# A change to a kernel

A Trainium2 kernel in raw Bass. Each change is traced through the code before it is run; then its result is given, and at the end why.

## The inputs

From the reference program:

~~~python
D_MODEL = 2048
BATCH = 1
SEQ = 256
DEPTH = 1
LRU_WIDTH = D_MODEL
LRU_BLOCKS = 16
LRU_BLOCK_DIM = LRU_WIDTH // LRU_BLOCKS
LRU_C = 8.0
CONV_WIDTH = 4
CONV_LEFT = 2
N_HEADS = 16
N_KV_HEADS = 4
HEAD_DIM = 128
GROUP = N_HEADS // N_KV_HEADS
ATTN_WIDTH = N_HEADS * HEAD_DIM
KV_WIDTH = N_KV_HEADS * HEAD_DIM
WINDOW = 128
BLOCK = 128
ROPE_THETA = 500000.0
ROT_DIM = HEAD_DIM // 4
NORM_EPS = 1e-6
IN_SPLITS = (LRU_WIDTH, LRU_WIDTH, ATTN_WIDTH, KV_WIDTH, KV_WIDTH, ATTN_WIDTH, D_MODEL, D_MODEL)
IN_WIDTH = sum(IN_SPLITS)
DEPTH_2 = 2
MIX_WIDTH = D_MODEL
A_HEAD_DIM = 64
A_WIDTH = 3 * D_MODEL // 8
A_Q_HEADS = A_WIDTH // A_HEAD_DIM
A_KV_HEADS = A_Q_HEADS // 3
A_GROUP = A_Q_HEADS // A_KV_HEADS
A_KV_WIDTH = A_KV_HEADS * A_HEAD_DIM
ATTN_BLOCK = 128
ROT_DIM_2 = A_HEAD_DIM // 4
B_WIDTH = D_MODEL // 4
B_CONV_WIDTH = 31
C_HEAD_DIM = 128
C_HEADS = (MIX_WIDTH - A_WIDTH - B_WIDTH) // C_HEAD_DIM
C_WIDTH = C_HEADS * C_HEAD_DIM
C_CONV_WIDTH = 4
CHUNK = 64
def setup_inputs(seed=0):
    out = dict(first_inputs(seed))
    for name, value in second_inputs(seed + 1).items():
        if name != "x":
            out[name + "_2"] = value
    return out
def setup_inputs(seed=0):
    import zlib
    import numpy as np
    out = dict(_drawn_inputs(seed))
    spreads = {}
    factors = {'lru_b_r': 8.0,
     'lru_b_i': 8.0,
     'attn_sink': 8.0,
     'norm_post_w': 3.465,
     'norm_w_2': 4.269,
     'q_norm_w_2': 8.0,
     'k_norm_w_2': 8.0,
     'sinks_2': 5.041,
     'b_conv_b_2': 7.038,
     'b_ln_w_2': 8.0,
     'b_ln_b_2': 8.0,
     'b_pw_b_2': 8.0,
     'c_onorm_w_2': 7.333}
    for name, (base, spread) in spreads.items():
        noise = np.random.default_rng([zlib.crc32(name.encode()), seed]).standard_normal(out[name].shape)
        drawn = base * np.exp(spread * noise) if base else spread * noise
        out[name] = __import__('jax').numpy.asarray(drawn.astype(out[name].dtype))
    for name, factor in factors.items():
        out[name] = (out[name] * factor).astype(out[name].dtype)
    return out
~~~

## The kernel

This version passes the check below. Parts that the changes do not touch are left out, as marked.

~~~python
import math
from collections import namedtuple
from contextlib import ExitStack, contextmanager
import numpy as np
import concourse.bass as bass
from concourse import mybir
F32 = mybir.dt.float32
F32R = mybir.dt.float32r
I32 = mybir.dt.int32
ACT = mybir.ActivationFunctionType
ALU = mybir.AluOpType
AX_X = mybir.AxisListType.X
P = 128
D = 2048
T = 256
KT = D // P
# ... lines 17 to 22 left out
V_COLS, V_STEP, V_ROWS = 268, 272, 7
# ... lines 24 to 26 left out
LRU_PASSES = KT // 2
# ... lines 28 to 34 left out
SLOT_LRU, SLOT_K, SLOT_V, SLOT_ATT = 0, 32, 36, 40
# ... lines 36 to 45 left out
    cols, parts, at = {}, [], 0
    def put(name, a):
        nonlocal at
        a = np.asarray(a, np.float32).reshape(P, -1)
        cols[name] = (at, a.shape[1])
        parts.append(a)
        at += a.shape[1]
# ... lines 53 to 93 left out
def phase(nc, name, sems, late=(), closing=None):
    with ExitStack() as stack:
# ... lines 96 to 100 left out
        with nc.Block() as block:
            @block.sync
            def _(sp):
                if closing is not None:
# ... lines 105 to 124 left out
    at, n = CONST_COLS[name]
# ... lines 126 to 151 left out
    at = [X0]
    def put(name, shape, dt=F32):
        t = nc.alloc_sbuf_tensor_at(name, shape, dt, offset=at[0])
        at[0] += 4 * math.prod(shape[1:])
        at[0] += -at[0] % 32
        return t
    def goto(offset):
        here = at[0]
        at[0] = offset
# ... lines 161 to 167 left out
def round_chunk(act, k, s, since, c):
    act.wait_ge(s.xscaled, since.xscaled + c + 1)
    act.activation(k.xn_hi[:, chunk(c)], k.x_whole[:, chunk(c)], ACT.Copy).then_inc(s.chunked, 1)
def split_chunk(dve, k, s, since, c):
    dve.wait_ge(s.chunked, since.chunked + c + 1)
    dve.tensor_tensor(k.xn_lo[:, chunk(c)], k.x_whole[:, chunk(c)], k.xn_hi[:, chunk(c)].bitcast(F32), ALU.subtract).then_inc(s.normed, 1)
# ... lines 174 to 177 left out
        ins = pe.matmul(k.aux[0][:, P * m:P * m + P], k.root[:, m:m + 1].to_broadcast([P, P]), k.ident[:], start=True, stop=True)
    ins.then_inc(s.spread, 1)
class Ring:
    def __init__(self, k, s, first, ready, last):
        self.k, self.s, self.first, self.ready, self.last = k, s, first, ready, last
        self.loaded = (s.loaded0, s.loaded1, s.loaded2, s.loaded3, s.loaded4)
    def place(self, n):
        return (self.first + n) % SLOTS
    def count(self, n):
        return self.first + n + 1
    def load(self, sp, n):
        if n < self.ready or n >= self.last:
            return
        if self.count(n) > SLOTS:
            sp.wait_ge(self.s.used, self.count(n) - SLOTS)
        sp.dma_start(self.k.w_raw[:, self.place(n)], self.k.w[self.first + n]).then_inc(self.loaded[self.place(n)], 16)
    def round(self, act, n):
        if n < self.ready or n >= self.last:
            return
        act.wait_ge(self.loaded[self.place(n)], 16 * ((self.first + n) // SLOTS + 1))
        act.activation(self.k.w_hi[:, self.place(n)], self.k.w_raw[:, self.place(n)], ACT.Copy).then_inc(self.s.rounded, 1)
    def residual(self, dve, n):
        if n < self.ready or n >= self.last:
            return
        at = self.place(n)
        dve.wait_ge(self.s.rounded, self.count(n))
        dve.tensor_tensor(self.k.w_lo[:, at], self.k.w_raw[:, at], self.k.w_hi[:, at].bitcast(F32), ALU.subtract)\
           .then_inc(self.s.split, 1)
    def residual_part(self, dve, n, part):
        if n < self.ready or n >= self.last:
            return
        at = self.place(n)
# ... lines 210 to 212 left out
        ins = dve.tensor_tensor(self.k.w_lo[:, at, here], self.k.w_raw[:, at, here], self.k.w_hi[:, at, here].bitcast(F32), ALU.subtract)
        if part == 3:
            ins.then_inc(self.s.split, 1)
    def await_slot(self, pe, n):
        pe.wait_ge(self.s.split, self.count(n))
    def features(self, pe, n, out, x_hi, x_lo, each=None, whole=True):
        w_hi, w_lo = (w[:, self.place(n)].rearrange("p (k f) -> p k f", k=KT) for w in (self.k.w_hi, self.k.w_lo))
        if whole:
            self.await_slot(pe, n)
        for kk in range(KT):
            if each is not None:
# ... lines 224 to 229 stand in the diff
        self.await_slot(pe, n)
        for kk in range(4):
            row = 4 * quarter + kk
            for m in range(2):
                t = slice(P * m, P * m + P)
                for j, (x, w) in enumerate(((x_hi, w_hi), (x_hi, w_lo), (x_lo, w_hi))):
                    ins = pe.matmul(outs[m], x[:, row, t], w[:, kk], start=row == 0 and j == 0, stop=row == KT - 1 and j == 2)
        ins.then_inc(self.s.used, 1)
    def last_tokens(self, pe, n, outs, x_hi, x_lo, first_half):
        w_hi, w_lo = (w[:, self.place(n)].rearrange("p (k f) -> p k f", k=4) for w in (self.k.w_hi, self.k.w_lo))
        self.await_slot(pe, n)
        for m in range(2):
            t = slice(P * m, P * m + P)
            for kk in range(4):
                row = KT - 4 + kk
                for j, (x, w) in enumerate(((x_hi, w_hi), (x_hi, w_lo), (x_lo, w_hi))):
                    ins = pe.matmul(outs[m], x[:, row, t], w[:, kk], start=False, stop=row == KT - 1 and j == 2)
            ins.then_inc(self.s.used if m else first_half, 1)
    def values_and_gates(self, pe, n, part, outs, x_hi, x_lo):
        w_hi, w_lo = (w[:, self.place(n), 0:V_ROWS * V_STEP].rearrange("p (k f) -> p k f", k=V_ROWS) for w in (self.k.w_hi, self.k.w_lo))
        self.await_slot(pe, n)
        for kk in range(V_ROWS):
            row = V_ROWS * part + kk
            for m in range(2):
                t = slice(P * m, P * m + P)
                for j, (x, w) in enumerate(((x_hi, w_hi), (x_hi, w_lo), (x_lo, w_hi))):
                    ins = pe.matmul(outs[m], x[:, row, t], w[:, kk, 0:V_COLS], start=row == 0 and j == 0, stop=False)
        ins.then_inc(self.s.used, 1)
# ... lines 258 to 272 left out
B1_SEMS = ("loaded0 loaded1 loaded2 loaded3 loaded4 rounded split used "
           "p1_in ident_in consts_in x0 x1 x2 x3 eps squared averaged rooted first0 first1 first2 first_rounded first_split second_rounded second_split scaled ascaled turned xrounded xsplit "
           "weights0 weights1 gated cleared chain exped ucopied conv gsig zcopied gates taken decay dsteps rounded_y ydone "
           "counted rotary_in rchain rlooked mask_in sink_in sinkready "
           "kcopied kroped kturned keyed vcopied qcopied roped qturned qevac scored0 scored1 soft0 soft1 "
           "exped0 exped1 flipped0 flipped1 fcopied0 fcopied1 mixed0 mixed1 yout0 yout1 yrounded0 yrounded1 ylo silued "
           "mlsig pa masig pb pbsum mturned mrounded msplit "
           "fin fchain flooked xt_in post_in w2_in out_half osq ow osum orstd oroot")
def first_parts(k, t, s):
    nc = k.nc
    z, aux = k.z, k.aux
    put, goto = k.put, k.goto
    ring = Ring(k, s, 0, 0, SLOTS_1 + AHEAD)
# ... lines 286 to 292 left out
    gate_r, gate_i, decay, tau = (put(n, [P, 2, 2, T]) for n in ("gate_r", "gate_i", "decay", "tau"))
# ... lines 294 to 296 left out
    S = [put(f"S{p}", [P, 2, 2, T]) for p in range(2)]
    keys = put("keys", [P, 4, T])
    gate = put("gate", [P, 4, T])
# ... lines 300 to 338 left out
    mixed, yout, yrounded = (s.mixed0, s.mixed1), (s.yout0, s.yout1), (s.yrounded0, s.yrounded1)
# ... lines 340 to 342 left out
    def tile(n):
        return z[n][:, 0:T]
    def pair(c):
        return (z[2 * (c % 2)][:, 0:Q], z[2 * (c % 2) + 1][:, 0:Q])
    def both(bank):
        return bank[:, 0:2 * T].rearrange("p (b t) -> p b t", b=2)
# ... lines 349 to 352 left out
    def sync(sp):
# ... lines 354 to 370 left out
        for n in range(3, SLOTS_1 + AHEAD):
            if n >= SLOTS:
                ring.load(sp, n)
            if n % 4 == 3 and n < 28:
                i = n // 4 + 1
                if i >= 2:
                    sp.wait_ge(s.gates, i - 1)
# ... lines 378 to 386 left out
            if n == SLOT_OUT + 4:
                sp.wait_ge(s.used, SLOT_OUT)
# ... lines 389 to 393 left out
    def gpsimd(pool):
        pool.memset(k.eps[:], NORM_EPS).then_inc(s.eps, 1)
        pool.iota(pos_1[:], [[P, 2], [0, ROT_1]], base=0, channel_multiplier=1).then_inc(s.counted, 1)
        for i in range(LRU_PASSES):
            for b in range(2):
                pool.wait_ge(s.taken, 8 * i + 8)
                u = u_all[:, 2 * i + b:2 * i + b + 1].to_broadcast([P, 2, T])
                pool.tensor_tensor(gate_i[:, b], gate_i[:, b], u, ALU.mult).then_inc(s.gated, 1)
    def scalar(act):
# ... lines 403 to 412 left out
        def round_quarter(q):
            act.wait_ge(quarter[q], 16)
            here = slice(Q * q, Q * q + Q)
            act.activation(k.w_hi[:, 0, here], k.w_raw[:, 0, here], ACT.Copy).then_inc(s.first_rounded if q < 3 else s.rounded, 1)
# ... lines 417 to 420 left out
        def round_x(c):
            for j in range(4 * c, 4 * c + 4):
                act.wait_ge(s.turned, j + 1)
                act.activation(k.xn_hi[:, j], aux[j % 4][:, 0:T], ACT.Copy, scale=col(P1_NORM, j)).then_inc(s.xrounded, 1)
# ... lines 425 to 433 left out
        for q in range(4):
            here = slice(Q * q, Q * q + Q)
            act.activation(k.w_hi[:, 1, here], k.w_raw[:, 1, here], ACT.Copy).then_inc(s.second_rounded if q < 3 else s.rounded, 1)
        ring.round(act, 2)
        def gate_inputs(i):
            act.wait_ge(s.used, 4 * i + 4)
            if i:
                act.wait_ge(s.zcopied, 2 * i)
            for b in range(2):
                act.activation(gsig[:, b], tile(2 + b), ACT.Sigmoid).then_inc(s.gsig, 1)
        def gates(i):
            if i:
                act.wait_ge(s.dsteps, 8 * i)
            act.wait_ge(s.gates, i + 1)
            for b in range(2):
                for d in range(2):
                    act.activation(gate_r[:, b, d], aux[2 * b + d][:, 0:T], ACT.Sigmoid,
                                   bias=col(P1_BR, 16 * d + 2 * i + b)).then_inc(s.taken, 1)
                    act.activation(gate_i[:, b, d], aux[2 * b + d][:, T:2 * T], ACT.Sigmoid,
                                   bias=col(P1_BI, 16 * d + 2 * i + b)).then_inc(s.taken, 1)
        def tanhs(i):
            act.wait_ge(s.taken, 8 * i + 8)
            if i == 0:
                act.wait_ge(s.chain, SOFTPLUS_STEPS)
            for b in range(2):
                for d in range(2):
                    n = 16 * d + 2 * i + b
                    act.activation(tau[:, b, d], gate_r[:, b, d], ACT.Tanh, scale=scale_t[:, n:n + 1])\
                       .then_inc(s.decay, 1)
        def exps_lru(i):
            for b in range(2):
                for d in range(2):
                    n = 16 * d + 2 * i + b
                    act.activation(decay[:, b, d], gate_r[:, b, d], ACT.Exp, scale=scale_a[:, n:n + 1])\
                       .then_inc(s.decay, 1)
            act.wait_ge(s.decay, 9 * i + 8)
            act.activation(tau[:], tau[:], ACT.Sqrt).then_inc(s.decay, 1)
        def input_copy(i, b):
            act.wait_ge(s.used, 4 * i + b + 1)
# ... lines 473 to 477 left out
        def round_y(i):
            act.wait_ge(s.dsteps, 8 * i + 8)
            act.activation(k.y_hi[:, 2 * i:2 * i + 2], y[:], ACT.Copy).then_inc(s.rounded_y, 1)
        for i in range(LRU_PASSES + 1):
            n = 4 * i
            if i:
                gate_inputs(i - 1)
                gates(i - 1)
# ... lines 486 to 489 left out
            if i < LRU_PASSES:
# ... lines 491 to 508 left out
        act.wait_ge(s.used, SLOT_K + 4)
# ... lines 510 to 526 left out
            act.activation(small[p][:, 4], small[p][:, 2], ACT.Exp).then_inc(exped[p], 1)
        def copy_weights(c, p):
            act.wait_ge(flipped[p], c + 1)
            for h in range(2):
                act.activation(S[p][:, h], both(aux[2 * p + h]), ACT.Copy).then_inc(fcopied[p], 1)
        def round_yb(c, p):
# ... lines 533 to 542 stand in the diff
                exps(c, 1)
            ring.round(act, n + 4)
            if c >= 0:
                copy_weights(c, 0)
                silu(c, 3)
            ring.round(act, n + 5)
# ... lines 549 to 554 left out
        for c in range(4):
            n = SLOT_ATT + 8 * c
            if c == 0:
                act.wait_ge(s.used, SLOT_V + 4)
# ... lines 559 to 561 left out
            act.wait_ge(s.used, n + 4)
# ... lines 563 to 576 left out
        def sigmoids(out, first, c, sem):
            act.wait_ge(s.used, first + 4 * c + 4)
# ... lines 579 to 592 left out
        def round_merged(c):
            for j in range(4 * c, 4 * c + 4):
                act.wait_ge(s.mturned, j + 1)
                act.activation(k.xn_hi[:, j], aux[j % 4][:, 0:T], ACT.Copy).then_inc(s.mrounded, 1)
# ... lines 597 to 608 left out
        def squares_out(c):
            if c < 3:
                act.wait_ge(s.used, SLOT_OUT + 4 * c + 4)
            after(act, s.osq, 2 * c)
            for m in range(2):
                if c == 3 and m == 0:
                    act.wait_ge(s.out_half, 1)
                elif c == 3:
                    act.wait_ge(s.used, SLOT_OUT + 16)
# ... lines 618 to 632 left out
    def vector(dve):
        dve.memset(padded[:], 0.0).then_inc(s.cleared, 1)
        dve.wait_ge(s.squared, 4)
        dve.tensor_reduce(k.mean[:], k.squares[:, :, 0:2], AX_X, ALU.add).then_inc(s.averaged, 1)
# ... lines 637 to 642 left out
        def split_quarter(q):
# ... lines 644 to 648 left out
            dve.tensor_tensor(k.w_lo[:, 0, here], k.w_raw[:, 0, here], k.w_hi[:, 0, here].bitcast(F32), ALU.subtract)\
               .then_inc(s.first_split if q < 3 else s.split, 1)
        def split_x(c):
            for j in range(4 * c, 4 * c + 4):
                dve.wait_ge(s.xrounded, j + 1)
                dve.scalar_tensor_tensor(out=k.xn_lo[:, j], in0=aux[j % 4][:, 0:T], scalar=col(P1_NORM, j),
                                         in1=k.xn_hi[:, j].bitcast(F32), op0=ALU.mult, op1=ALU.subtract).then_inc(s.xsplit, 1)
# ... lines 656 to 667 left out
        for q in range(4):
# ... lines 669 to 673 left out
            dve.tensor_tensor(k.w_lo[:, 1, here], k.w_raw[:, 1, here], k.w_hi[:, 1, here].bitcast(F32), ALU.subtract)\
# ... lines 675 to 689 left out
        def open_gates(i):
            dve.wait_ge(s.gsig, 2 * i + 2)
            for b in range(2):
                dve.tensor_tensor(g_all[:, b], tile(2 + b), gsig[:, b], ALU.mult).then_inc(s.zcopied, 1)
        def scan(i):
            def step(n):
                dve.wait_ge(s.dsteps, 8 * i + n)
            dve.wait_ge(s.decay, 9 * i + 9)
            dve.scalar_tensor_tensor(out=tau[:], in0=decay[:], scalar=1.0, in1=tau[:], op0=ALU.add,
                                     op1=ALU.mult).then_inc(s.dsteps, 1)
            step(1)
            dve.wait_ge(s.gated, 2 * i + 2)
            dve.tensor_tensor(tau[:], tau[:], gate_i[:], ALU.mult).then_inc(s.dsteps, 1)
            step(2)
            for b in range(2):
                dve.tensor_tensor_scan(gate_r[:, b, 0], decay[:, b, 0], tau[:, b, 0], 0.0, ALU.mult,
                                       ALU.add).then_inc(s.dsteps, 1)
                dve.tensor_tensor_scan(gate_r[:, b, 1, ::-1], decay[:, b, 1, ::-1], tau[:, b, 1, ::-1], 0.0,
                                       ALU.mult, ALU.add).then_inc(s.dsteps, 1)
        def outputs_lru(i):
            dve.wait_ge(s.dsteps, 8 * i + 6)
            dve.tensor_tensor(gate_r[:, :, 0], gate_r[:, :, 0], gate_r[:, :, 1], ALU.add).then_inc(s.dsteps, 1)
            dve.wait_ge(s.zcopied, 2 * i + 2)
            dve.wait_ge(s.dsteps, 8 * i + 7)
            dve.tensor_tensor(y[:], gate_r[:, :, 0], g_all[:], ALU.mult).then_inc(s.dsteps, 1)
        def split_y(i):
            dve.wait_ge(s.rounded_y, i + 1)
            dve.tensor_tensor(k.y_lo[:, 2 * i:2 * i + 2], y[:], k.y_hi[:, 2 * i:2 * i + 2].bitcast(F32),
                              ALU.subtract).then_inc(s.ydone, 1)
        for i in range(LRU_PASSES + 1):
# ... lines 720 to 728 left out
            if i < LRU_PASSES:
# ... lines 730 to 733 left out
            if i == 2:
                rlink = chain(dve, s.rchain)
                dve.wait_ge(s.counted, 1)
# ... lines 737 to 765 left out
            dve.wait_ge(sem, base + 3)
            dve.tensor_tensor(q[:, :, 0:32], a, b, ALU.add).then_inc(sem, 1)
        dve.wait_ge(s.rlooked, 3)
        for m in range(2):
            dve.wait_ge(s.kcopied, m + 1)
            rotate(m, s.kroped, 4 * m)
        for w in range(4):
# ... lines 773 to 778 stand in the diff
                dve.scalar_tensor_tensor(out=S[p][:, h], in0=both(aux[2 * p + h]), scalar=HEAD_DIM_1 ** -0.5,
                                         in1=mask[:], op0=ALU.mult, op1=ALU.add).then_inc(soft[p], 1)
            dve.wait_ge(soft[p], M * c + 2)
            m = small[p]
            dve.tensor_reduce(m[:, 0], S[p][:].rearrange("p h b t -> p (h b) t"), AX_X, ALU.max).then_inc(soft[p], 1)
            dve.wait_ge(soft[p], M * c + 3)
# ... lines 785 to 802 left out
        def open_heads(c, p):
            dve.wait_ge(mixed[p], c + 1)
            dve.wait_ge(s.silued, 4 * c + 2 * p + 2)
            dve.tensor_tensor(y_now[p][:], both(aux[2 * p]), gate[:, 2 * p:2 * p + 2], ALU.mult).then_inc(yout[p], 1)
# ... lines 807 to 826 left out
                split_yb(c, 1)
        for c in range(4):
            n = SLOT_ATT + 8 * c
            finish_chunk(c - 1, n)
            for m in range(2):
                dve.wait_ge(s.qcopied, 2 * c + m + 1)
# ... lines 833 to 842 stand in the diff
                ring.residual(dve, n + 3 + w)
        for c in range(1, 4):
            residuals(SLOT_ML + 4 * c)
        dve.wait_ge(s.mlsig, 8)
        def gate_a(c):
            dve.wait_ge(s.used, SLOT_PA + 4 * c + 4)
# ... lines 849 to 857 left out
        def gate_b(c):
            dve.wait_ge(s.used, SLOT_PB + 4 * c + 4)
# ... lines 860 to 864 left out
        def split_merged(c):
            for j in range(4 * c, 4 * c + 4):
                dve.wait_ge(s.mrounded, j + 1)
                dve.tensor_tensor(k.xn_lo[:, j], aux[j % 4][:, 0:T], k.xn_hi[:, j].bitcast(F32), ALU.subtract)\
# ... lines 869 to 906 left out
        dve.tensor_reduce(oss_sum[:], oss[:], AX_X, ALU.add).then_inc(s.osum, 1)
        dve.wait_ge(s.orstd, 1)
        dve.reciprocal(k.post_root[:], k.post_root[:]).then_inc(s.oroot, 1)
    def tensor(pe):
# ... lines 911 to 930 left out
        def gates(i):
            pe.wait_ge(s.conv, 8 * i + 8)
            pe.wait_ge(s.weights1 if i % 2 else s.weights0, 16 * (i // 2 + 1))
            if i:
                pe.wait_ge(s.taken, 8 * i)
# ... lines 936 to 940 left out
            ins.then_inc(s.gates, 1)
# ... lines 942 to 946 left out
        for i in range(LRU_PASSES):
            for b in range(2):
                if i:
                    pe.wait_ge(s.ucopied, 2 * (i - 1) + b + 1)
                    ring.features(pe, 4 * i + b, tile(b), k.xn_hi, k.xn_lo)
                else:
                    ring.features(pe, b, tile(b), k.xn_hi, k.xn_lo, (first_rows, second_rows)[b], False)
            for b in range(2):
                if i:
                    pe.wait_ge(s.zcopied, 2 * (i - 1) + b + 1)
                ring.features(pe, 4 * i + 2 + b, tile(2 + b), k.xn_hi, k.xn_lo)
            gates(i)
        pe.wait_ge(s.ucopied, 2 * LRU_PASSES)
        for w in range(4):
            ring.tokens(pe, SLOT_K + w, w, pair(0), k.xn_hi, k.xn_lo)
# ... lines 962 to 970 left out
        pe.wait_ge(s.zcopied, 2 * LRU_PASSES)
        for w in range(4):
            ring.tokens(pe, SLOT_V + w, w, pair(1), k.xn_hi, k.xn_lo)
            if w == 1:
                pe.wait_ge(s.taken, 8 * LRU_PASSES)
# ... lines 976 to 1009 left out
        for c in range(4):
            n = SLOT_ATT + 8 * c
            pe.wait_ge(s.kcopied, 2)
            if c:
                pe.wait_ge(s.qcopied, 2 * c)
            for w in range(4):
                ring.tokens(pe, n + w, w, pair(0), k.xn_hi, k.xn_lo)
                finish_chunk(c - 1, w)
            for j in range(4):
# ... lines 1019 to 1026 stand in the diff
                    else:
                        pe.wait_ge(s.keyed, 2)
                    turn_heads(s.qturned, s.roped, 8 * c)
                if j == 1:
                    if c:
                        pe.wait_ge(yout[0], c)
                    scores(c, 0)
                if j == 2:
# ... lines 1035 to 1041 stand in the diff
                if c == 0 and w == 0:
                    pe.wait_ge(s.qcopied, 8)
                ring.tokens(pe, SLOT_ML + 4 * c + w, w, pair(c), k.xn_hi, k.xn_lo)
                if c == 0:
                    finish_chunk(3, w)
        pe.wait_ge(s.ydone, LRU_PASSES)
# ... lines 1048 to 1054 left out
        for c in range(4):
# ... lines 1056 to 1059 left out
            for w in range(4):
                ring.tokens(pe, SLOT_MA + 4 * c + w, w, pair(c), k.xn_hi, k.xn_lo)
        def turn_merged(c):
            for j in range(4 * c, 4 * c + 4):
                jj = j - 4 * c
                if c == 0:
                    pe.wait_ge(yout[jj // 2], 4)
# ... lines 1067 to 1082 left out
        for c in range(4):
# ... lines 1084 to 1087 left out
            for w in range(4):
                if c == 0:
                    pe.wait_ge(s.msplit, 4 * w + 4)
                if c < 3 or w < 3:
                    ring.tokens(pe, SLOT_OUT + 4 * c + w, w, pair(c), k.xn_hi, k.xn_lo)
                else:
                    ring.last_tokens(pe, SLOTS_1 - 1, pair(3), k.xn_hi, k.xn_lo, s.out_half)
# ... lines 1095 to 1098 left out
LAYER_SEMS = (
    "loaded0 loaded1 loaded2 loaded3 loaded4 rounded split used "
    "p2_in narrow_in tables_in "
    "joined turned xsplit squared_x averaged rooted spread rowed whole xscaled chunked normed gscaled "
# ... lines 1103 to 1106 left out
    "rounded12 split12 bg zcopied rows_in negexp gexped gchain sums scalars scexps "
    "copied conv silued squared summed std norm "
# ... lines 1109 to 1112 left out
    "ux0 ux1 ucopied0 ucopied1 xturned0 xturned1 xx0 xx1 uu0 uu1 ucopy0 ucopy1 ww0 ww1 wt0 wt1 "
    "ws vnew kv so sstate ocopied osq orstd on oturned osteps ygated orounded olo "
    "xin added out_half stored weight_in")
FIRST_COUNTS = {
    "rounded": 155, "split": 155, "used": 152, "p1_in": 16, "ident_in": 16,
    "consts_in": 32, "x0": 16, "x1": 16, "x2": 16, "x3": 16, "eps": 1, "squared": 4, "averaged": 1, "rooted": 2,
# ... lines 1119 to 1125 stand in the diff
    "fcopied0": 8, "fcopied1": 8, "mixed0": 4, "mixed1": 4, "yout0": 4, "yout1": 4, "yrounded0": 4, "yrounded1": 4,
    "ylo": 8, "silued": 16, "mlsig": 8, "pa": 8, "masig": 8, "pb": 8, "pbsum": 8, "mturned": 16, "mrounded": 16,
    "msplit": 16, "fin": 32, "fchain": 18, "flooked": 2, "xt_in": 16, "post_in": 16, "w2_in": 16, "out_half": 1,
    "osq": 8, "ow": 8, "osum": 1, "orstd": 1, "oroot": 1,
}
LAYER_COUNTS = {
    "p2_in": 16, "tables_in": 144,
    "narrow_in": 32, "xin": 16, "weight_in": 16, "whole": 28, "rounded": 68, "squared_x": 2, "rooted": 2, "gsig": 4,
    "chunked": 4, "kcopied": 2, "emptied": 44, "krstd": 2, "qcopied": 6, "rstd": 6, "rounded12": 1, "zcopied": 6, "negexp": 1,
    "gexped": 2, "exped0": 15, "copied": 18, "fcopied0": 6, "yrounded0": 3, "exped1": 15, "scexps": 2, "silued": 18,
# ... lines 1136 to 1143 left out
    "added": 8, "turned": 28, "used": 68, "spread": 1, "kturned": 2, "qturned": 6, "bg": 1, "rows_in": 16, "scored0": 3,
# ... lines 1145 to 1150 left out
def shared_names():
    first, layer = B1_SEMS.split(), LAYER_SEMS.split()
# ... lines 1153 to 1155 left out
    taken = dict(zip(fresh[len(own):], spare))
    return own, {n: taken[n] if n in taken else n for n in layer}
# ... lines 1158 to 1169 left out
        at = TICK_K * (i - i % 2 if i < PAIRED else i)
        places.setdefault((SLOT_ZC + at // KT, at % KT), []).append(step)
    for at, name, c in STATES:
# ... lines 1173 to 1179 left out
def layer_parts(k, t, s, layer):
# ... lines 1181 to 1186 left out
    own, place = shared_names()
    since = record(**{n: FIRST_COUNTS.get(place[n], 0) + layer * count for n, count in LAYER_COUNTS.items()})
    ring = Ring(k, s, SLOTS_1 + layer * SLOTS_2, AHEAD, SLOTS_2 + (AHEAD if more else 0))
    goto = k.goto
    def put(name, shape, dt=F32):
        return k.put(f"{name}_{layer}", shape, dt)
# ... lines 1193 to 1217 left out
    for r in range(2):
        A, AT, X, U, XT = (put(f"{n}{r}", [P, H, CHUNK]) for n in ("A", "AT", "X", "U", "XT"))
# ... lines 1220 to 1237 left out
    S = [put(f"S{p}", [P, 2, 3 * P]) for p in range(2)]
# ... lines 1239 to 1244 left out
    before, not_before = put("before", [P, CHUNK]), put("not_before", [P, CHUNK])
# ... lines 1246 to 1287 left out
    mixed, yout, yrounded = (s.mixed0, s.mixed1), (s.yout0, s.yout1), (s.yrounded0, s.yrounded1)
# ... lines 1289 to 1291 left out
    def tile(n):
        return z[n][:, 0:T]
# ... lines 1294 to 1297 left out
    def both(bank):
        return bank[:, 0:2 * T].rearrange("p (b t) -> p b t", b=2)
    def bank4(bank):
        return bank[:, 0:512].rearrange("p (u t) -> p u t", u=4)
# ... lines 1302 to 1305 left out
    def six(bank):
        return bank[:, 0:H * CHUNK].rearrange("p (h t) -> p h t", h=H)
    def three(bank):
        return bank[:, 0:G * P].rearrange("p (g t) -> p g t", g=G)
    def part4(bank, u):
        return bank[:, P * u:P * u + P]
# ... lines 1312 to 1338 left out
    def sync(sp):
# ... lines 1340 to 1360 left out
        there, arrived = (t["state"], k.kept) if more else (t["out"], s.stored)
        for n in range(8, SLOTS_2 + AHEAD):
            ring.load(sp, n)
            if n == 12:
                sp.wait_ge(s.used, since.used + 8)
# ... lines 1366 to 1369 left out
            if n == SLOT_OUT2 + 4:
                sp.wait_ge(s.used, since.used + SLOT_OUT2)
# ... lines 1372 to 1376 left out
            if n in (SLOT_OUT2 + 11, SLOT_OUT2 + 13, SLOT_OUT2 + 17):
                c = (SLOT_OUT2 + 11, SLOT_OUT2 + 13, SLOT_OUT2 + 17).index(n)
                for m in range(2):
                    sp.wait_ge(s.added, since.added + 2 * c + m + 1)
                    sp.dma_start(there[:, m, cols(c)], x_t[:, m, cols(c)]).then_inc(arrived, 16)
        for m in range(2):
            sp.wait_ge(s.added, since.added + 7 + m)
            sp.dma_start(there[:, m, cols(3)], x_t[:, m, cols(3)]).then_inc(arrived, 16)
        if more:
            sp.wait_ge(s.weight_in, since.weight_in + 16)
    def scalar(act):
# ... lines 1388 to 1390 left out
        for j in range(4 * first_c, KT):
            act.wait_ge(s.turned, since.turned + j - 4 * first_c + 1)
            act.activation(k.raw_hi[:, j], aux[j % 4][:, 0:T], ACT.Copy, scale=k.norm_w[:, j:j + 1])
            act.activation(k.x_whole[:, j], aux[j % 4][:, 0:T], ACT.Copy, scale=k.norm_w[:, j:j + 1]).then_inc(s.whole, 1)
# ... lines 1395 to 1420 left out
        def key_in(b):
            if b == 0:
                act.wait_ge(s.p2_in, since.p2_in + 16)
            act.wait_ge(s.used, since.used + SLOT_KV + b + 1)
            act.activation(q_raw[1][:, b], tile(2 + b), ACT.Copy, scale=col(P2_KN)).then_inc(s.kcopied, 1)
            act.activation(q_sq[:, b], tile(2 + b), ACT.Square).then_inc(s.emptied, 1)
        def root(bank, out, sem, before):
            act.activation(out, both(bank), ACT.Ln, bias=k.eps[:], scale=1.0 / HEAD_DIM_2).then_inc(sem, 1)
# ... lines 1429 to 1441 left out
        for b in range(2):
            act.activation(z12[:, b, 0::2], z[b][:, T:V_COLS:2], ACT.Copy).then_inc(s.zcopied, 1)
            for hf in range(2):
                act.activation(z12[part_of(1 - hf), b, 1::2], z[b][part_of(hf), T + 1:V_COLS:2], ACT.Copy).then_inc(s.zcopied, 1)
            act.activation(values[:, b], tile(b), ACT.Copy).then_inc(s.emptied, 1)
        def query_in(j):
            i = j // 2
            act.wait_ge(s.used, since.used + SLOT_Q + j + 1)
# ... lines 1450 to 1464 left out
        def open_a(j):
            act.wait_ge(s.used, since.used + SLOT_ZA + j + 1)
            act.activation(za[:, j], tile(bank_of(SLOT_ZA + j)), ACT.Silu).then_inc(s.emptied, 1)
        for n in range(SLOT_Q + 1, SLOT_D):
# ... lines 1469 to 1476 left out
            if n == 22:
# ... lines 1478 to 1481 left out
                act.wait_ge(s.zcopied, since.zcopied + 6)
                act.activation(beta[:], z12[:, :, 0:H], ACT.Sigmoid).then_inc(s.gexped, 1)
        def exps(u):
            p, c = u % 2, u // 2
            act.wait_ge(soft[p], soft_since[p] + M * c + 6)
            for h in range(2):
                for b in range(2):
                    i = 2 * h + b
                    there = S[p][:, h, 0:P] if b == 0 else S[p][:, h, P:3 * P]
                    act.activation(there, there, ACT.Exp, bias=small[p][:, 1, i:i + 1],
# ... lines 1492 to 1499 left out
        def round_a(u):
            p, c = u % 2, u // 2
            act.wait_ge(yout[p], yout_since[p] + c + 1)
            act.activation(k.y_hi[:, u], y_now[p][:], ACT.Copy).then_inc(yrounded[p], 1)
        def head_in(h, i):
            n = SLOT_D + 3 * h + i
            act.wait_ge(s.used, since.used + n + 1)
# ... lines 1507 to 1510 left out
            if h:
                act.wait_ge(s.silued, since.silued + silus_before(h))
# ... lines 1513 to 1515 left out
        def silu_qk(h):
# ... lines 1517 to 1519 left out
            if h % 2:
                for e in range(2):
                    for i in range(2):
                        ins = act.activation(swapped(qk[:, 2 * h + i], 1 - e), swapped(conv[:, i], e), ACT.Silu)
                    ins.then_inc(s.silued, 1)
            else:
                act.activation(qk[:, 2 * h:2 * h + 2], conv[:, 0:2], ACT.Silu).then_inc(s.silued, 1)
            act.wait_ge(s.conv, since.conv + 9 * h + 9)
            if h % 2:
                for e in range(2):
                    act.activation(swapped(v_all[:, h], 1 - e), swapped(conv[:, 2], e), ACT.Silu).then_inc(s.silued, 1)
            else:
                act.activation(v_all[:, h:h + 1], conv[:, 2:3], ACT.Silu).then_inc(s.silued, 1)
            act.wait_ge(s.silued, since.silued + silus_before(h) + 1 + h % 2)
# ... lines 1534 to 1544 left out
        def decays(g):
            for n, decay in enumerate((before_decay, until_decay)):
                act.wait_ge(s.masked, since.masked + 4 * g + 2 * n + 2)
                act.activation(decay[:, :, 2 * g:2 * g + 2], decay[:, :, 2 * g:2 * g + 2], ACT.Exp).then_inc(s.decays, 1)
# ... lines 1549 to 1596 left out
        def open_b(j):
            act.wait_ge(s.used, since.used + SLOT_ZB + j + 1)
            if j == 0:
                act.wait_ge(s.conv, since.conv + 9 * H)
            act.activation(zb[:, j], tile(bank_of(SLOT_ZB + j)), ACT.Silu).then_inc(s.emptied, 1)
        def open_c(j):
            act.wait_ge(s.used, since.used + SLOT_ZC + j + 1)
            act.activation(zc[:, j], tile(bank_of(SLOT_ZC + j)), ACT.Silu).then_inc(s.emptied, 1)
        def end_keys(r):
            act.wait_ge(s.scalars, since.scalars + 3)
            for h in range(H):
                if h % 3 == 0:
                    act.wait_ge(kscaled[r], kscaled_since[r] + h // 3 + 1)
                bank = banks[r][h // 3]
# ... lines 1611 to 1686 left out
        def round_next(c):
            if c == 0:
                act.wait_ge(s.weight_in, since.weight_in + 16)
            for j in range(4 * c, 4 * c + 4):
                act.wait_ge(s.turned, since.turned + KT + j + 1)
                act.activation(k.raw_hi[:, j], aux[j % 4][:, 0:T], ACT.Copy, scale=k.norm_w[:, j:j + 1])
                act.activation(k.x_whole[:, j], aux[j % 4][:, 0:T], ACT.Copy, scale=k.norm_w[:, j:j + 1]).then_inc(s.whole, 1)
# ... lines 1694 to 1698 left out
    def vector(dve):
# ... lines 1700 to 1703 left out
        def join(c):
            for m in range(2):
                there = x_in[:, m, cols(c)]
                dve.scalar_tensor_tensor(out=there, in0=k.weighed[:, c, m], scalar=k.post_root[:, m:m + 1], in1=there,
                                         op0=ALU.mult, op1=ALU.add).then_inc(s.joined, 1)
        def split_x(c):
            for j in range(4 * c, 4 * c + 4):
                dve.wait_ge(s.whole, since.whole + j - 4 * first_c + 1)
# ... lines 1712 to 1721 left out
        dve.tensor_reduce(k.mean[:], k.squares[:] if layer else k.squares[:, :, 0:1], AX_X, ALU.add).then_inc(s.averaged, 1)
# ... lines 1723 to 1725 left out
        def scale_gate(j):
            dve.wait_ge(s.used, since.used + 2 * j + 2)
# ... lines 1728 to 1761 left out
        for n in range(1, SLOT_KV):
# ... lines 1763 to 1771 left out
            if n >= 4:
                dve.wait_ge(s.whole, since.whole + wholes)
# ... lines 1774 to 1788 left out
        def rotate(raw, bank, turned, rooted, sem, base, out):
# ... lines 1790 to 1792 left out
            dve.tensor_tensor(out, both(bank), sin_b, ALU.mult).then_inc(sem, 1)
# ... lines 1794 to 1831 left out
        dve.wait_ge(s.zcopied, since.zcopied + 6)
# ... lines 1833 to 1847 left out
        def soften(u):
# ... lines 1849 to 1857 left out
            dve.tensor_reduce(by_unit[:, :, 0], S[p][:, :, 0:P], AX_X, ALU.max).then_inc(soft[p], 1)
            dve.tensor_reduce(by_unit[:, :, 1], S[p][:, :, P:3 * P], AX_X, ALU.max).then_inc(soft[p], 1)
# ... lines 1860 to 1866 left out
        def normalise(u):
# ... lines 1868 to 1874 left out
            for h in range(2):
                for b in range(2):
                    i = 2 * h + b
                    there = S[p][:, h, 0:P] if b == 0 else S[p][:, h, P:3 * P]
                    dve.tensor_scalar(there, there, m[:, 0, i:i + 1], None, ALU.mult).then_inc(soft[p], 1)
        def open_heads(u):
# ... lines 1881 to 1886 left out
            dve.tensor_tensor(y_now[p][:], aux[2 * p][:, 0:T], za[:, u], ALU.mult).then_inc(yout[p], 1)
# ... lines 1888 to 1998 left out
        def grow_queries(g):
# ... lines 2000 to 2002 left out
            for i in range(2):
                q = qk[:, 2 * (2 * g + i)].rearrange("p (r t) -> p r t", r=2)
                there = grown[g][:].rearrange("p (r h) t -> p r h t", r=2)[:, :, i]
                dve.wait_ge(s.norm, since.norm + 2 * (2 * g + i) + 1)
                dve.tensor_tensor(there, q, there, ALU.mult).then_inc(s.gout, 1)
# ... lines 2008 to 2137 left out
        def add(c):
            if c < 3:
                dve.wait_ge(s.used, since.used + SLOT_OUT2 + OUT_LAST[c] + 1)
            for m in range(2):
                if c == 3 and m == 0:
                    dve.wait_ge(s.out_half, since.out_half + 1)
                elif c == 3:
                    dve.wait_ge(s.used, since.used + SLOTS_2)
                dve.tensor_tensor(x_t[:, m, cols(c)], pair(c)[m], x_t[:, m, cols(c)], ALU.add).then_inc(s.added, 1)
        def split_next(c):
            dve.wait_ge(s.whole, since.whole + KT + 4 * c + 4)
# ... lines 2149 to 2157 left out
    def tensor(pe):
# ... lines 2159 to 2169 left out
        def first_rows(kk):
# ... lines 2171 to 2174 left out
            if kk >= 4 * first_c:
                pe.wait_ge(s.xsplit, since.xsplit + kk - 4 * first_c + 1)
                if kk + 4 < KT:
                    pe.wait_ge(s.whole, since.whole + kk + 1)
# ... lines 2179 to 2182 left out
        for j in range(B):
# ... lines 2184 to 2187 left out
            if j == 0:
                pe.wait_ge(s.whole, since.whole + wholes)
# ... lines 2190 to 2203 left out
        for kk in range(KT - 2 * V_ROWS):
# ... lines 2205 to 2229 left out
        def scores(u):
            p, c = u % 2, u // 2
            pe.wait_ge(s.roped, since.roped + 4 * c + 4)
            if c:
                pe.wait_ge(yout[p], yout_since[p] + c)
# ... lines 2235 to 2238 left out
            for h in range(2):
                here = slice(64 * h, 64 * h + 64)
                for b in range(2):
                    there = slice(0, P) if b == 0 else slice(P, 3 * P)
# ... lines 2243 to 2269 left out
        def branch_product():
            pe.wait_ge(s.tables_in, since.tables_in + 144)
            pe.wait_ge(s.hid, since.hid + B)
            pe.wait_ge(yout[0], yout_since[0] + 3)
# ... lines 2274 to 2295 left out
        for n in range(SLOT_Q, SLOT_ZB):
# ... lines 2297 to 2304 left out
            ring.features(pe, n, tile(bank_of(n)), k.xn_hi, k.xn_lo, within)
# ... lines 2306 to 2336 left out
        def values_by_token(r):
            if r == 0:
                pe.wait_ge(yout[1], yout_since[1] + 3)
            else:
                pe.wait_ge(kended[1], kended_since[1] + H)
            pe.wait_ge(s.silued, since.silued + silus_before(H))
# ... lines 2343 to 2345 left out
        def block(bank, h, hf):
            return bank[part_of(hf), CHUNK * h:CHUNK * h + CHUNK]
# ... lines 2348 to 2361 left out
        def by_block(bank, left, right):
            for h, hf in halves_of_heads():
                ins = pe.matmul(block(bank, h, hf), left[part_of(hf), h], right[part_of(hf), h], start=True, stop=True)
            return ins
        def turn_blocks(bank, x):
            for h, hf in halves_of_heads():
                ins = pe.matmul(block(bank, h, hf), x[part_of(hf), h], ident_c[part_of(hf)], start=True, stop=True)
# ... lines 2369 to 2474 left out
        for n in range(SLOT_ZB, SLOT_OUT2):
# ... lines 2476 to 2479 left out
            ring.features(pe, n, tile(bank_of(n)), k.xn_hi, k.xn_lo, between)
# ... lines 2481 to 2487 left out
        def turn_next(c):
            pe.wait_ge(s.added, since.added + 2 * c + 2)
            if c:
                pe.wait_ge(s.whole, since.whole + KT + 4 * c)
# ... lines 2492 to 2517 left out
    def gpsimd(pool):
# ... lines 2519 to 2542 left out
        for g in range(G):
# ... lines 2544 to 2546 left out
            for r in range(2):
                there = before_decay[:, r, 2 * g:2 * g + 2]
                pool.tensor_tensor(there, there, over(beta[:, r, 2 * g:2 * g + 2], 2, CHUNK), ALU.mult).then_inc(s.weighted, 1)
# ... lines 2550 to 2552 left out
def whole(k, t):
    nc = k.nc
    def closing(sp, s):
        sp.sem_clear(k.kept)
        sp.wait_ge(s.stored, FIRST_COUNTS.get(place["stored"], 0) + 8 * 16)
        sp.sem_clear(s.stored)
    own, place = shared_names()
    with phase(nc, "all", B1_SEMS + " " + " ".join(own), (place["stored"],), lambda sp, s: closing(sp, at_layer(s))) as s:
        def at_layer(s):
            every = s._asdict()
            return record(sbuf=s.sbuf, **{n: every[there] for n, there in place.items()})
        later = at_layer(s)
        parts = [first_parts(k, t, s)]
        k.first = s
# ... lines 2567 to 2590 left out
def build(nc, t):
    with ExitStack() as stack:
# ... lines 2593 to 2596 left out
        k.put, k.goto = put, goto = placed(nc)
        k.w_raw, k.w_hi = put("w_raw", [P, SLOTS, SLOT_COLS]), put("w_hi", [P, SLOTS, SLOT_COLS], F32R)
        k.y_at = goto(X0)
        k.w_lo = put("w_lo", [P, SLOTS, SLOT_COLS], F32R)
# ... lines 2601 to 2604 left out
        k.ident, k.ones, k.blocks = (put(n, [P, P]) for n in ("ident", "ones", "blocks"))
        k.eps = put("eps", [P, 1])
        k.squares, k.mean, k.root = put("squares", [P, 2, 4]), put("mean", [P, 2]), put("root", [P, 2])
        k.post_root, k.warm = put("post_root", [P, 2]), put("warm", [P, 1])
        k.root_row = put("root_row", [P, T])
        k.norm_w = put("norm_w", [P, KT])
# ... lines 2611 to 2617 stand in the diff
        k.x_whole = put("x_whole", [P, KT, T])
        k.raw_at = k.middle + 3840
        goto(k.raw_at)
        k.raw_hi, k.raw_lo = (put(n, [P, KT, T], F32R) for n in ("raw_hi", "raw_lo"))
        k.kept = stack.enter_context(nc.semaphore("kept"))
        k.z = [stack.enter_context(nc.psum_tensor(f"z{n}", [P, 2 * T], F32)) for n in range(4)]
        k.aux = [stack.enter_context(nc.psum_tensor(f"aux{n}", [P, 2 * T], F32)) for n in range(4)]
        whole(k, t)
def value_slots(matrix, values, gates):
    rows = np.zeros((KT, P, V_STEP), np.float32)
    rows[:, :, 0:T] = matrix[:, values:values + T].reshape(KT, P, T)
    rows[:, :, T:V_COLS] = matrix[:, gates:gates + V_COLS - T].reshape(KT, P, V_COLS - T)
# ... lines 2630 to 2689 left out
def kernel(**inputs):
# ... lines 2691 to 2697 left out
    t["state"] = nc.dram_tensor("state_dram", (P, 2, D), F32, kind="Internal").ap()
# ... lines 2699 to 2702 left out
~~~

## The check

Each version is built for the chip and then run in the instruction-level simulator with its race detector on. The run must end, and the outputs must be finite and agree with the reference within bounds. A version can fail by a data race, a semaphore race, a deadlock, NaN or inf, wrong values, a read of memory that it has not written, or a refusal by the build. The simulator fills memory that was never written with NaN and refuses most reads of bytes that still belong to an earlier tile.

## Change 1, to the kernel above

~~~diff
--- before.py
+++ after.py
@@ -224,6 +224,16 @@
                 each(kk)
             for j, (w, x) in enumerate(((w_hi, x_hi), (w_hi, x_lo), (w_lo, x_hi))):
                 ins = pe.matmul(out, w[:, kk], x[:, kk], start=kk == 0 and j == 0, stop=kk == KT - 1 and j == 2)
+        ins.then_inc(self.s.used, 1)
+    def halves(self, pe, n, bank, x, each=None, whole=True):
+        w_hi, w_lo = (w[:, self.place(n)].rearrange("p (k f) -> p k f", k=KT) for w in (self.k.w_hi, self.k.w_lo))
+        if whole:
+            self.await_slot(pe, n)
+        for kk in range(KT):
+            if each is not None:
+                each(kk)
+            pe.matmul(bank[:, 0:2 * T].rearrange("p (b t) -> p b t", b=2), w_hi[:, kk], x[:, :, kk], start=kk == 0, stop=False)
+            ins = pe.matmul(bank[:, 0:T], w_lo[:, kk], x[:, 0, kk], start=False, stop=kk == KT - 1)
         ins.then_inc(self.s.used, 1)
     def tokens(self, pe, n, quarter, outs, x_hi, x_lo):
         w_hi, w_lo = (w[:, self.place(n)].rearrange("p (k f) -> p k f", k=4) for w in (self.k.w_hi, self.k.w_lo))
@@ -533,10 +543,8 @@
             act.wait_ge(yout[p], c + 1)
             act.activation(yb_hi[:, 4 * c + 2 * p:4 * c + 2 * p + 2], y_now[p][:], ACT.Copy).then_inc(yrounded[p], 1)
         def silu(c, j):
-            act.wait_ge(s.used, SLOT_ATT + 8 * c + 4 + j + 1)
-            if c:
-                act.wait_ge(yout[j // 2], c)
-            act.activation(gate[:, j], tile(2 + j % 2), ACT.Silu).then_inc(s.silued, 1)
+            act.wait_ge(s.zcopied, 2 * LRU_PASSES + 4 * c + j + 1)
+            act.activation(gate[:, j], gate[:, j], ACT.Silu).then_inc(s.silued, 1)
         def finish_chunk(c, n):
             ring.round(act, n + 3)
             if c >= 0:
@@ -773,6 +781,12 @@
             ring.residual(dve, SLOT_V + 3 + w)
         dve.wait_ge(s.mask_in, 16)
         dve.wait_ge(s.sinkready, 2)
+        def sum_gate(c, j):
+            dve.wait_ge(s.used, SLOT_ATT + 8 * c + 4 + j + 1)
+            if c:
+                dve.wait_ge(yout[j // 2], c)
+            there = z[2 + j % 2]
+            dve.tensor_tensor(gate[:, j], there[:, 0:T], there[:, T:2 * T], ALU.add).then_inc(s.zcopied, 1)
         def soften(c, p):
             dve.wait_ge(scored[p], c + 1)
             for h in range(2):
@@ -833,10 +847,14 @@
                 rotate(m, s.roped, 8 * c + 4 * m)
             ring.residual(dve, n + 7)
             ring.residual(dve, n + 8)
+            sum_gate(c, 0)
             soften(c, 0)
+            sum_gate(c, 1)
             ring.residual(dve, n + 9)
+            sum_gate(c, 2)
             soften(c, 1)
             ring.residual(dve, n + 10)
+            sum_gate(c, 3)
         finish_chunk(3, SLOT_ML)
         def residuals(n):
             for w in range(4):
@@ -1019,8 +1037,8 @@
                 if c == 0 and j < 2:
                     pe.wait_ge(s.vcopied, 2)
                 else:
-                    pe.wait_ge(s.silued, 4 * c + j - 1)
-                ring.features(pe, n + 4 + j, tile(2 + j % 2), k.xn_hi, k.xn_lo)
+                    pe.wait_ge(s.zcopied, 2 * LRU_PASSES + 4 * c + j - 1)
+                ring.halves(pe, n + 4 + j, z[2 + j % 2], k.xn)
                 if j == 0:
                     if c:
                         pe.wait_ge(yout[1], c)
@@ -1035,7 +1053,7 @@
                     scores(c, 1)
         for c in range(4):
             if c == 1:
-                pe.wait_ge(s.silued, 16)
+                pe.wait_ge(s.zcopied, 2 * LRU_PASSES + 16)
             elif c:
                 pe.wait_ge(s.mlsig, 2 * (c - 1))
             for w in range(4):
@@ -1119,7 +1137,7 @@
     "first0": 16, "first1": 16, "first2": 16, "first_rounded": 3, "first_split": 3, "second_rounded": 3,
     "second_split": 3, "scaled": 6, "ascaled": 2, "turned": 16, "xrounded": 16, "xsplit": 16, "weights0": 64,
     "weights1": 64, "gated": 16, "cleared": 1, "chain": 26, "exped": 1, "ucopied": 16, "conv": 64, "gsig": 16,
-    "zcopied": 16, "gates": 8, "taken": 64, "decay": 72, "dsteps": 64, "rounded_y": 8, "ydone": 8, "counted": 1,
+    "zcopied": 32, "gates": 8, "taken": 64, "decay": 72, "dsteps": 64, "rounded_y": 8, "ydone": 8, "counted": 1,
     "rotary_in": 16, "rchain": 19, "rlooked": 3, "mask_in": 16, "sink_in": 16, "sinkready": 2, "kcopied": 2,
     "kroped": 8, "kturned": 2, "keyed": 2, "vcopied": 2, "qcopied": 8, "roped": 32, "qturned": 8, "qevac": 8,
     "scored0": 4, "scored1": 4, "soft0": 48, "soft1": 48, "exped0": 20, "exped1": 20, "flipped0": 4, "flipped1": 4,
@@ -2611,7 +2629,8 @@
         k.cos_t, k.sin_t = put("cos_t", [P, T]), put("sin_t", [P, T])
         k.xn_at = (SBUF_END - 8 * KT * T) // LINE * LINE
         k.middle = goto(k.xn_at)
-        k.xn_hi, k.xn_lo = (put(n, [P, KT, T], F32R) for n in ("xn_hi", "xn_lo"))
+        k.xn = put("xn", [P, 2, KT, T], F32R)
+        k.xn_hi, k.xn_lo = (k.xn[:, i] for i in range(2))
         goto(k.xn_at)
         k.junk = put("junk", [P, D])
         goto(k.xn_at + 4 * KT * T)
~~~

### Trace

1. The diff, hunk by hunk.
 - `Ring.halves` (new, PE): per `kk`, one 512-column matmul into a whole bank and one 256-column matmul into its first half; increments `used`.
 - `silu` (ACT): source moves from PSUM `tile(2 + j % 2)` to SBUF `gate[:, j]`, in place; the waits on `used` and `yout` give way to one on `zcopied`.
 - `sum_gate` (DVE, new): reads both halves of `z[2 + j % 2]`, writes `gate[:, j]`, increments `zcopied`.
 - The DVE chunk loop: four `sum_gate` calls around `soften` and `residual`.
 - PE chunk loop: wait on `zcopied` instead of `silued`; `halves` instead of `features`.
 - PE before the ML slots at `c == 1`: `zcopied >= 2 * LRU_PASSES + 16`.
 - `FIRST_COUNTS["zcopied"]`: 16 to 32.
 - `build`: one tensor `xn [P, 2, KT, T]`, with `xn_hi` and `xn_lo` as views.

2. `halves`, arithmetic and bank. `bank[:, 0:2 * T]` is 512 fp32, 2048 bytes: exactly one bank. The moving operand `x[:, :, kk]` is [128, 2, 256] with an outer step of KT*T = 4096 elements; partitions stay in dim 0. At kk=0 the first matmul has `start=True` and clears the bits of the whole bank, then writes columns 0..511. The second, `start=False`, adds `w_lo*x_hi` to columns 0..255. At kk=7 both add. At kk=15 the second has `stop=True`. So the first half holds w_hi·x_hi + w_lo·x_hi, the second w_hi·x_lo: the same three products as `features`. Does the second half suffer from never having its own `stop=True`? The Trainium skill's PSUM page says that `last_mm` behaves as 0x0, so the sums on the chip are complete. The arithmetic closes.

3. `xn` layout. 2*16*256*4 = 32768 bytes at `xn_at`, which is `SBUF_END - 8 * KT * T` rounded down: the same 32768. View 0 begins at `xn_at`, view 1 at `xn_at + 16384`, as two consecutive `put` calls of 16384 bytes gave before. Indexing such as `k.xn_hi[:, j]` and `x_hi[:, row, t]` works on the views. Both halves are written before the chunk loop, since the K and V slots have read them through `ring.tokens`. Closed.

4. `zcopied` counts. `open_gates` on DVE gives 2 per pass, 8 passes: 16 = 2 * LRU_PASSES. `sum_gate` adds 16, also on DVE, reaching 32. The table now reads 32, and `since` derives from it for the later layers. `silu(0, 0)` waits for 17, `silu(2, 1)` for 26, `silu(3, 3)` for 32. Each value names exactly the matching sum in DVE program order. Closed.

5. Bank reuse. c=0, j=0 and j=1 wait `vcopied >= 2`; j=2 waits for 16+0+1 = 17, the sum of z[2] at j=0; j=3 waits for 18, the sum of z[3]. c=1, j=0 waits for 16+4-1 = 19, the sum (0, 2) from z[2]; c=3, j=3 waits for 30, the sum (3, 1). ML chunk 1 writes `pair(1)`, z[2] and z[3], after 32, when all sums are done. Does ACT still read these banks for silu? No: it reads `gate`. No PE write overlaps the DVE read.

6. `gate` reuse. `sum_gate(c, j)` waits `yout[j // 2] >= c`, which `open_heads(c - 1, ...)` increments after it read the gate. `open_heads` itself waits for `silued >= 4c + 2p + 2`, so the in-place silu was complete before. ACT's dropped `yout` wait is carried through `zcopied`. The write-after-write and write-after-read orders close. What occupied the bytes of `gate` before c=0 depends on placement lines left out.

7. Does the DVE order deadlock with PE? For chunk c, n = 40 + 8c. `sum_gate(c, 0)` needs `used >= n + 5`: `halves(n + 4)`, which comes before the query turning and scores. `soften(c, 0)` needs scores, issued after `halves(n + 5)`; hence `sum_gate(c, 1)`, needing `used >= n + 6`, is already satisfied. PE at j=2 needs 16+4c+1, which is `sum_gate(c, 0)`: given. `sum_gate(c, 2)` needs `halves(n + 6)`; `soften(c, 1)` needs the scores after it. PE at j=3 needs 16+4c+2, `sum_gate(c, 1)`: given. `sum_gate(c, 3)` then needs `halves(n + 7)`, whose residual n+7 stood before all four sums. `residual(n + 9)` waits for ACT's round of that slot, and the ACT calls in that stretch are left out, so whether silu(c, 2) precedes that round is not visible. The `silu(c, 3)` call printed in `finish_chunk` follows `sum_gate(c, 3)` without a cycle.

8. Operands of the added DVE instruction: `dve.tensor_tensor(gate[:, j], there[:, 0:T], there[:, T:2 * T], ALU.add)`. `there = z[2 + j % 2]`, and `k.z` comes from `nc.psum_tensor(f"z{n}", [P, 2 * T], F32)`. Both `in0` and `in1` are therefore tensor inputs in PSUM; neither is a `[P, 1]` pointer scalar. Is that legal for DVE? The Trainium skill's PSUM page states that a VectorE instruction may take at most one tensor input from PSUM, and that with two the chip reads the second as zeros without an error. Thus the operand pair breaks a rule on the first of the 16 calls, on every schedule.

9. Do the printed neighbours contain such a pair, or an exemption that covers it? `open_gates` takes `tile(2 + b)` with `gsig` in SBUF; `soften` takes `both(aux[...])` with `mask`; `open_heads` takes `aux` with `gate`; `add` takes `pair(c)[m]` with `x_t`. Each has one PSUM input. The page's exemptions are pointer scalars and the match-value pairs; an add is neither. The suspicion stands.

10. How does it surface? On the chip, zeros for the second operand would drop w_hi·x_lo from the gate: finite, and slightly wrong. The page's "no error" concerns the chip. A check on operands when the instruction is built would stop the kernel before any value exists. The printed code does not show the builder's check. A refusal fits an operand rule that can be decided statically from the two memory spaces; wrong values are the alternative should nothing refuse it.

11. Weighing. Accumulation, layout, counts, bank reuse and the visible ordering close; the hidden ACT order and earlier use of `gate` remain open but point to no fault. The certain fault is `sum_gate` with two PSUM tensor inputs, met when the instruction is built. The forecast is a refusal by the build, with wrong values second.

Verdict before the run: the build refuses it (chance of passing: 9 in 100).

### Result

The version was refused by the build.

~~~text
AssertionError: tensor_tensor: in0 and in1 cannot both be in PSUM; an instruction reads at most one non-scalar input from PSUM (copy one to SBUF first)
  line 2595, in whole: @block.vector
  line 2598, in _: part.vector(dve)
  line 850, in vector: sum_gate(c, 0)
  line 789, in sum_gate: dve.tensor_tensor(gate[:, j], there[:, 0:T], there[:, T:2 * T], ALU.add).then_inc(s.zcopied, 1)
~~~

## Trying a fix

Step 8 found this fault. The message's `in0` and `in1` are its `there[:, 0:T]` and `there[:, T:2 * T]`; line 850 is `sum_gate(c, 0)`, and line 789 is the add. One PSUM input reduced over both halves supplies the same sum without a staging copy.

~~~diff
--- before.py
+++ after.py
@@ -787,5 +787,5 @@
                 dve.wait_ge(yout[j // 2], c)
             there = z[2 + j % 2]
-            dve.tensor_tensor(gate[:, j], there[:, 0:T], there[:, T:2 * T], ALU.add).then_inc(s.zcopied, 1)
+            dve.tensor_reduce(gate[:, j], there[:, 0:2 * T].rearrange("p (b t) -> p t b", b=2), AX_X, ALU.add).then_inc(s.zcopied, 1)
         def soften(c, p):
             dve.wait_ge(scored[p], c + 1)
~~~

The reduction has one tensor input, [P, T, 2], and folds each token's two halves into the [P, T] output. It is still one DVE instruction, so all `zcopied` counts stay and no extra SBUF is needed. The remaining risks are the permuted view, the second half's missing `stop=True` in the simulator, and left-out ACT lines or placements. The printed waits order every bank and `gate` reuse, which outweighs them. Chance of passing: 82 in 100.

The patched version passed the check.

The pass confirms that one reduced PSUM input replaces the refused pair and that the view builds; it was not run on a chip. The patch cures the fault and gives up no part of the change. It adds no wait. The forecast's "The printed waits order every bank and `gate` reuse" claims too much: the printed waits cover reuse between chunks, while the earlier holder of `gate`'s bytes rests on left-out lines.

## Why change 1 failed

The deciding rule is that a VectorE instruction may take at most one tensor input from PSUM; the Trainium skill's PSUM page states it, and the builder enforces it. Before the change, `features` accumulated all three products into the same 256 columns, so the gate needed no sum: `silu` read `tile(2 + j % 2)` as its one tensor input, on ScalarE.

On a chip. The build refuses this version, so no program exists and nothing reaches a chip.

The trace in hindsight. The forecast was right, and step 8 decided it. Step 10 left open whether the builder checks the operand pair; the refusal settles that it does, so the alternative, wrong values, falls away for this check.

Step 6 left open who held the bytes of `gate` earlier, and step 7 left open the ACT order around `silu(c, 2)`; both rest on left-out lines. The refusal says nothing of them, but the patched version keeps the same waits and places and passed. It also keeps `halves`, the `xn` layout and the count of 32, so steps 2 to 5 agree with that pass.

To carry over. When a change gives a Vector engine instruction two tensor inputs, check the memory of both: at most one may be in PSUM, even when both are halves of one bank. Pointer scalars do not count, nor do the inputs of the match-value pairs.
